# A change to a kernel

A Trainium2 kernel in raw Bass. Each change is traced through the code before it is run; then its result is given, and at the end why.

## The inputs

From the reference program:

~~~python
D_MODEL = 1024
BATCH = 1
SEQ = 512
DEPTH = 1
MEM_LEN = 256
N_MIXERS = 4
GROUP_WIDTH = D_MODEL // N_MIXERS
N_HEADS = 4
HEAD_DIM = GROUP_WIDTH // N_HEADS
GLA_KEY_DIM = HEAD_DIM // 2
GLA_LOWRANK = 16
GLA_GATE_NORM = 16.0
GDN_CONV = 4
CHUNK = 64
ROPE_BASE = 10000.0
XATTN_HEADS = 4
XATTN_HEAD_DIM = D_MODEL // XATTN_HEADS
D_FF = 2816
FFN_CONV = 3
EPS = 1e-6
IN_SPLITS = (
    GROUP_WIDTH, GROUP_WIDTH, GROUP_WIDTH, GROUP_WIDTH,
    GROUP_WIDTH, GROUP_WIDTH, GROUP_WIDTH, N_HEADS, N_HEADS, GROUP_WIDTH,
    N_HEADS * GLA_KEY_DIM, N_HEADS * GLA_KEY_DIM, GROUP_WIDTH, GLA_LOWRANK, GROUP_WIDTH,
    GROUP_WIDTH, GROUP_WIDTH, GROUP_WIDTH, GROUP_WIDTH,
)
IN_WIDTH = sum(IN_SPLITS)
DEPTH_2 = 2
RNN_WIDTH = 1024
RNN_BLOCKS = 16
RNN_CONV = 4
LRU_C = 8.0
NSA_HEADS = 16
NSA_KV_HEADS = 4
HEAD_DIM_2 = 64
GQA_REP = NSA_HEADS // NSA_KV_HEADS
CMP_BLOCK = 32
CMP_STRIDE = 16
CMP_HIDDEN = 128
SLC_BLOCK = 64
SLC_TOPK = 4
WINDOW = 256
Q_CHUNK = 64
SC_CONV = 3
def setup_inputs(seed=0):
    out = dict(first_inputs(seed))
    for name, value in second_inputs(seed + 1).items():
        if name != "x":
            out[name + "_2"] = value
    return out
def setup_inputs(seed=0):
    import zlib
    import numpy as np
    out = dict(_drawn_inputs(seed))
    spreads = {}
    factors = {'gdn_norm_w': 6.518,
     'gla_gk_bias': 8.0,
     'gla_norm_w': 6.05,
     'hgrn_norm_w': 5.979,
     'xattn_norm_w': 8.0,
     'mem_norm_w': 8.0,
     'norm_ffn_post_2': 3.081,
     'lru_b_r_2': 8.0,
     'lru_b_i_2': 7.516,
     'cmp_pe_k_2': 32.809,
     'cmp_pe_v_2': 8.0,
     'sc_conv_b_2': 6.023,
     'ffn_conv_b_2': 3.478,
     'ffn_norm_w': 8.0}
    for name, (base, spread) in spreads.items():
        noise = np.random.default_rng([zlib.crc32(name.encode()), seed]).standard_normal(out[name].shape)
        drawn = base * np.exp(spread * noise) if base else spread * noise
        out[name] = __import__('jax').numpy.asarray(drawn.astype(out[name].dtype))
    for name, factor in factors.items():
        out[name] = (out[name] * factor).astype(out[name].dtype)
    return out
~~~

## The kernel

This version passes the check below. Parts that the changes do not touch are left out, as marked.

~~~python
from contextlib import ExitStack
import numpy as np
import concourse.bass as bass
from concourse import mybir
ALU = mybir.AluOpType
ACT = mybir.ActivationFunctionType
F32 = mybir.dt.float32
F32R = mybir.dt.float32r
U32 = mybir.dt.uint32
I32 = mybir.dt.int32
AX_X = mybir.AxisListType.X
P = 128
T = 512
D = 1024
KT = D // P
MEM = 256
TT = T // P
# ... lines 18 to 20 left out
HD = 64
NQ = 16
NG = 4
# ... lines 24 to 28 left out
RING = 6
HIGH = 3
SLOT_KT = 8
# ... lines 32 to 46 left out
def packed(tables):
    tables = {k: np.ascontiguousarray(v, dtype=np.float32) for k, v in tables.items()}
    at, where = 0, {}
    for k, v in tables.items():
        where[k] = (at, at + v.shape[1])
        at += v.shape[1]
    return np.concatenate(list(tables.values()), axis=1), where
def constants():
    part = np.arange(P)
    tok = np.arange(T)
    c = both = {}
    c["ident"] = np.eye(P)
    c["ones"] = np.ones((P, P))
# ... lines 60 to 62 left out
    c = first = {}
    rot = np.zeros((P, P))
    for d in range(P):
        if d % HD < HD // 2:
            rot[d + HD // 2, d] = -1.0
        else:
            rot[d - HD // 2, d] = 1.0
    c["rotate_half"] = rot
    c["upto"] = (part[:, None] <= part[None, :]) * 1.0
    c["scan_keep"] = np.broadcast_to((tok % P != 0) * 1.0, (P, T))
    freqs = (np.float32(10000.0) ** (-np.arange(0, HD, 2, dtype=np.float32) / HD)).astype(np.float32)
    c["freq"] = freqs[part % (HD // 2)][:, None]
    log_gamma = np.log(1.0 - np.exp2(-5.0 - np.arange(HEADS)))
    rel = tok[None, :] - part[:, None]
    for h in range(HEADS):
        c[f"decay{h}"] = np.where(rel >= 0, np.exp(log_gamma[h] * np.maximum(rel, 0)), 0.0) * HD ** -0.5
    s, t = part[:, None] % 32, np.arange(32)[None, :]
    small = [(s // (2 * b) == t // (2 * b)) & (s % (2 * b) < b) & (t % (2 * b) >= b) for b in LEVELS[:5]]
    c["small_masks"] = np.concatenate([m * 1.0 for m in small + [s == t]], axis=1)
# ... lines 82 to 89 left out
    inv = (np.float32(500000.0) ** (-np.arange(8, dtype=np.float32) / 8)).astype(np.float32)
    ang = (tok[None, :].astype(np.float32) * inv[part % 8][:, None]).astype(np.float32).astype(np.float64)
# ... lines 92 to 104 left out
        forced = (j == 0) | (j == t // HD)
        c[f"block_bias{i}"] = np.where(64 * j <= t, np.where(forced, 1.0e4, 0.0), NEG)
    j, i = np.meshgrid(np.arange(NBLK), np.arange(NBLK), indexing="ij")
    c["earlier"] = np.broadcast_to((i < j).reshape(1, 64) * 1.0, (P, 64))
    return packed(both), packed(first), packed(second)
def level_masks():
    s, t = np.arange(P)[:, None], np.arange(P)[None, :]
    out = [((s // (2 * b) == t // (2 * b)) & (s % (2 * b) < b) & (t % (2 * b) >= b)) for b in LEVELS]
    out.append(s == t)
    return np.stack(out, axis=1).astype(np.float32)
LEVELS = (1, 2, 4, 8, 16, 32, 64)
VECTORS = {
    "mix_norm": KT, "att_norm": KT, "mem_norm": KT, "ffn_norm": KT, "final_norm": KT,
    "gdn_conv": 4 * 6, "gdn_norm": 1, "gla_norm": 1, "hgrn_norm": 1, "gla_bias": 1,
    "a_log": HEADS, "dt_bias": HEADS, "ffn_conv_0": 3 * 2 * FT,
    "mix_pre_0": KT, "mix_post_0": KT, "ffn_pre_0": KT, "ffn_post_0": KT,
    "mix_pre_1": KT, "mix_post_1": KT, "ffn_pre_1": KT, "ffn_post_1": KT,
# ... lines 122 to 124 left out
    "mod_b": 96, "cond": KT, "pe_k": 16, "pe_v": 16,
# ... lines 126 to 130 left out
        self.count += 1
        instruction.then_inc(self.semaphore, 1)
        self.engine.wait_ge(self.semaphore, self.count)
class Kernel:
    def __init__(self, nc, ctx, dram):
# ... lines 136 to 143 stand in the diff
        self.weights_split = ctx.enter_context(nc.semaphore("weights_split"))
        self.next_split = 0
        self.stored = ctx.enter_context(nc.semaphore("stored"))
        self.stage_sems, self.in_use = ctx.enter_context(ExitStack()), []
        self.tiles, self.first_tile = [], {}
        for name, (n_out, kt) in PRODUCTS.items():
            self.first_tile[name] = len(self.tiles)
            for j in range(n_out):
                for k0 in range(0, kt, SLOT_KT):
                    self.tiles.append((name, j, k0, min(SLOT_KT, kt - k0)))
    def sem(self, name):
        self.in_use.append(self.stage_sems.enter_context(self.nc.semaphore(name)))
        return self.in_use[-1]
    def clear_stage_semaphores(self):
        nc, used = self.nc, self.in_use
        with nc.Block() as block:
            @block.gpsimd
            def _(pool):
                for semaphore in used:
                    pool.sem_clear(semaphore)
# ... lines 164 to 169 stand in the diff
    def rounded(self, ap):
        tensor = ap.tensor
        if tensor.name not in self.aliases:
            self.aliases[tensor.name] = self.nc.alloc_sbuf_tensor_at(
                f"rounded_{tensor.name}", list(tensor.shape), F32R, offset=self.place[tensor.name])
        return bass.AP(tensor=self.aliases[tensor.name], offset=ap.offset, ap=ap.ap)
    def const(self, name):
        for table, where in self.tables:
            if name in where:
                a, b = where[name]
                return table[:, a:b]
    def vec(self, name):
        a, b = self.vec_at[name]
        return self.vecs[:, a:b]
    def chunks(self, name):
        return -(-PRODUCTS[name][1] // SLOT_KT)
    def load_weights(self, sp, first, last):
        for i in range(first, min(last, len(self.tiles))):
            name, j, k0, n = self.tiles[i]
            if i >= RING:
                sp.wait_ge(self.weights_used, i - RING + 1)
            sp.dma_start(self.ring[:, i % RING, 0:n, :], self.dram["w_" + name][j, :, k0:k0 + n, :]
                         ).then_inc(self.weights_landed[i % RING], 16)
    def load_ahead(self, sp, name):
        first = self.first_tile[name]
        self.load_weights(sp, first + RING, first + PRODUCTS[name][0] * self.chunks(name) + RING)
    def product_done(self, name, j):
        return self.first_tile[name] + (j + 1) * self.chunks(name)
    def split_weights(self, dve, name, j):
        nc = self.nc
        last = min(self.first_tile[name] + (j + 1) * self.chunks(name) + 2,
                   self.first_tile[{"mix_in": "mix_out", "ab_in": "ab_out"}[name]]
                   if name in ("mix_in", "ab_in") else len(self.tiles))
        for i in range(self.next_split, last):
            n = self.tiles[i][3]
            raw, high = self.ring[:, i % RING, 0:n, :], self.high[:, i % HIGH, 0:n, :]
            dve.wait_ge(self.weights_landed[i % RING], 16 * (i // RING + 1))
            if i >= HIGH:
                dve.wait_ge(self.weights_used, i - HIGH + 1)
            nc.vector.tensor_copy(self.rounded(high), raw).then_inc(self.weights_rounded, 1)
            dve.wait_ge(self.weights_rounded, i + 1)
            nc.vector.tensor_tensor(self.rounded(raw), raw, self.rounded(high), ALU.subtract).then_inc(self.weights_split, 1)
        self.next_split = max(last, self.next_split)
    def product(self, pe, name, rhs, width, evacuated, between=None, inputs_ready=None):
        n_out, kt = PRODUCTS[name]
        i = self.first_tile[name]
        for j in range(n_out):
# ... lines 217 to 219 left out
            for k0 in range(0, kt, SLOT_KT):
                pe.wait_ge(self.weights_split, i + 1)
                n = min(SLOT_KT, kt - k0)
                for k in range(n):
                    if j == 0 and inputs_ready is not None:
                        pe.wait_ge(inputs_ready, k0 + k + 1)
                    w_high = self.rounded(self.high[:, i % HIGH, k, :])
                    w_low = self.rounded(self.ring[:, i % RING, k, :])
# ... lines 228 to 237 left out
def split(k, link, high, value):
    link(k.nc.vector.tensor_copy(k.rounded(high), value))
    return k.nc.vector.tensor_tensor(k.rounded(value), value, k.rounded(high), ALU.subtract)
def prepare(k, name, src, gain, high, low, width=T):
# ... lines 242 to 244 left out
    with nc.Block() as block:
        @block.scalar
        def _(act):
            for j in range(KT):
# ... lines 249 to 252 left out
                nc.scalar.copy(k.rounded(high[:, j, :]), low[:, j, :]).then_inc(rounded, 1)
# ... lines 254 to 265 left out
def add_squares(k, pool, squared, added, width=T):
    nc = k.nc
    for j in range(KT):
# ... lines 269 to 272 left out
        else:
            pool.wait_ge(added, j)
            nc.gpsimd.tensor_tensor(total, total, sq, ALU.add).then_inc(added, 1)
# ... lines 276 to 281 left out
        self.k.nc.tensor.matmul(self.bank, self.k.const("ones"), self.k.sum_sq[:, 0:self.width],
                                start=True, stop=True).then_inc(self.summed, 1)
# ... lines 284 to 291 left out
def boundary(k, name, first_gain, add, gain=None, shift=None, y=None):
    nc = k.nc
    first = Root(k, name + "_a")
# ... lines 295 to 299 left out
    with nc.Block() as block:
# ... lines 301 to 305 left out
                nc.tensor.matmul(total, k.const("ones"), k.squares[:, j % 2, :], start=(j == 0),
                                 stop=(j == KT - 1)).then_inc(summed, 1)
        @block.scalar
        def _(act):
# ... lines 310 to 319 left out
            nc.scalar.activation(k.rstd, total, ACT.Sqrt, bias=k.const("eps"), scale=1.0 / D).then_inc(root, 1)
# ... lines 321 to 325 left out
        def _(dve):
# ... lines 327 to 340 left out
            for j in range(KT + 1):
# ... lines 342 to 344 left out
                if j >= 1:
                    dve.wait_ge(shifted, j)
                    low = k.n_low[:, j - 1, :]
# ... lines 348 to 350 left out
def load_inputs(k):
    nc = k.nc
    loaded = k.sem("inputs_loaded")
    with nc.Block() as block:
        @block.scalar
        def _(act):
            act.dma_start(k.tables[0][0][:], k.dram["consts_0"]).then_inc(loaded, 16)
            act.dma_start(k.tables[1][0][:], k.dram["consts_1"]).then_inc(loaded, 16)
            act.dma_start(k.masks[:], k.dram["masks"]).then_inc(loaded, 16)
            act.dma_start(k.vecs[:], k.dram["vecs"]).then_inc(loaded, 16)
        @block.sync
        def _(sp):
            sp.dma_start(k.h[:], k.dram["x_t"]).then_inc(loaded, 16)
            k.load_weights(sp, 0, RING)
            sp.wait_ge(loaded, 5 * 16)
def load(k, name, pairs):
    nc = k.nc
    loaded = k.sem(name + "_loaded")
    with nc.Block() as block:
        @block.sync
        def _(sp):
            for dst, src in pairs:
                sp.dma_start(dst, k.dram[src]).then_inc(loaded, 16)
# ... lines 374 to 377 left out
    for name, dst, first in (("mem_k", k.mem_k, 6), ("mem_v", k.mem_vt, 8)):
# ... lines 379 to 410 left out
def turn(k, name, groups):
    nc = k.nc
    turned, kept = k.sem(name + "_turned"), k.sem(name + "_kept")
    with nc.Block() as block:
# ... lines 415 to 423 left out
        def _(act):
            for g, (pieces, dst) in enumerate(groups):
                act.wait_ge(turned, g + 1)
                nc.scalar.copy(dst, k.psum[:, g % 4, 0:len(pieces) * P]).then_inc(kept, 1)
class Modulation:
    def __init__(self, k, name, first, n, every=1, lag=2, per=1):
        self.k, self.name, self.first, self.n, self.every, self.lag, self.per = k, name, first, n, every, lag, per
        self.rowed, self.kept, self.summed = (k.sem(f"{name}_{s}") for s in ("mod_rowed", "mod_kept", "mod_summed"))
    def load(self, sp, c):
        if c < self.n:
# ... lines 434 to 436 left out
            sp.dma_start(self.k.mod_w[:, i % 2], self.k.dram["mod_w"][i]).then_inc(self.k.mod_loaded[i % 2], 16)
    def load_beside(self, sp, name):
        k = self.k
        first, per = k.first_tile[name] + RING, k.chunks(name)
# ... lines 441 to 469 left out
    def keep_row(self, act, c):
# ... lines 471 to 475 left out
        self.k.nc.scalar.copy(self.k.mod_row[:, c % 2, :], self.k.psum[:, 4 + c % 2, 0:256]).then_inc(self.kept, 1)
# ... lines 477 to 497 left out
def mixer_projection(k):
# ... lines 499 to 510 left out
    up, x_ready, logs, negs, cum_done = (k.sem("dec_" + s) for s in ("up", "x", "logs", "negs", "cum"))
# ... lines 512 to 518 left out
    low = [k.cum[:, i, :] for i in range(3)]
# ... lines 520 to 524 left out
    with nc.Block() as block:
        @block.sync
        def _(sp):
            sp.dma_start(positions, k.dram["positions"]).then_inc(given, 16)
            sp.dma_start(gla_up[64:96, :], k.dram["gla_up"]).then_inc(given, 16)
            first = k.first_tile[name]
# ... lines 531 to 614 left out
        def _(act):
# ... lines 616 to 625 left out
            def unit_roots():
                act.wait_ge(summed, 1)
                nc.scalar.activation(k.l2[:], k.psum[:, 6, 0:32], ACT.Sqrt, bias=k.const("eps")).then_inc(rooted, 1)
            def misc_keep():
                act.wait_ge(turned, 1)
                nc.scalar.copy(k.misc_tok[:], k.psum[:, 7, :]).then_inc(kept, 1)
# ... lines 632 to 653 left out
            def key_keep(g):
                act.wait_ge(keys_turned, g + 1)
                nc.scalar.copy(k.k_tok[:, 2 * g:2 * g + 2, :], k.psum[:, 4 + g, :]).then_inc(keys_kept, 1)
            def gc_keep():
                act.wait_ge(accumulated, 1)
                nc.scalar.copy(k.gc_tok, k.psum[:, 7, 0:16]).then_inc(gc_kept, 1)
# ... lines 660 to 695 left out
        def _(dve):
            link = Link(dve, steps)
            w = k.vec("gdn_conv")
            def convolve(i):
# ... lines 700 to 703 left out
                for tap in range(1, 4):
                    step = nc.vector.scalar_tensor_tensor(
                        k.z[:, j, :], k.conv_in[:, i, tap:tap + T], w[:, 6 * tap + col:6 * tap + col + 1],
                        k.z[:, j, :], ALU.mult, ALU.add)
# ... lines 708 to 710 left out
            def angles():
# ... lines 712 to 719 left out
                link(nc.vector.tensor_scalar(ang, ang, k.const("freq"), None, ALU.mult))
                link(nc.vector.tensor_scalar(turns, ang, 1.0 / TWO_PI, ROUND, ALU.mult, ALU.add))
                link(nc.vector.tensor_scalar(turns, turns, ROUND, None, ALU.subtract))
                for c in (C1, C2, C3):
                    link(nc.vector.scalar_tensor_tensor(ang, turns, -c, ang, ALU.mult, ALU.add))
# ... lines 725 to 733 left out
            def step_sizes():
                dve.wait_ge(kept, 1)
                link(nc.vector.tensor_tensor(x, k.misc_tok[:, :, 0:HEADS],
                                             k.vec("dt_bias").unsqueeze(1).broadcast_to([P, TT, HEADS]), ALU.add))
                nc.vector.tensor_scalar(pos, x, 0.0, None, ALU.max).then_inc(aready, 1)
            def gate_bias():
                dve.wait_ge(up, 1)
                nc.vector.tensor_scalar(low[0], k.psum[:, 4, :], k.vec("gla_bias"), None, ALU.add
                                        ).then_inc(x_ready, 1)
            def log_gates():
                dve.wait_ge(gates_up, 1)
                dve.wait_ge(aready, 1)
                link(nc.vector.tensor_tensor(pos, pos, ex, ALU.add))
                link(nc.vector.tensor_tensor(pos, pos, k.small[:, 3, 0:HEADS].unsqueeze(1)
                                             .broadcast_to([P, TT, HEADS]), ALU.mult))
                nc.vector.tensor_scalar(g_tok, pos, -1.0, None, ALU.mult).then_inc(gs, 1)
            def log_sigmoids():
                for i in range(3):
                    dve.wait_ge(logs, i + 1)
                    nc.vector.scalar_tensor_tensor(low[i], src[i], 0.0, tmp[i], ALU.min, ALU.subtract
                                                   ).then_inc(negs, 1)
                dve.wait_ge(negs, 3)
                link(nc.vector.tensor_scalar(low[0], low[0], 1.0 / 16.0, None, ALU.mult))
            def accumulate(i):
                nc.vector.tensor_tensor_scan(k.cum[:, i, :], k.const("scan_keep"), low[i], 0.0,
                                             ALU.mult, ALU.add).then_inc(cum_done, 1)
            def limit(h):
                if h == 0:
                    dve.wait_ge(gc_kept, 2)
                dve.wait_ge(rows_up, h + 1)
                dve.wait_ge(rows_risen, h + 1)
                for c in range(TT):
                    i = c * HEADS + h
# ... lines 767 to 773 left out
            def mask(h):
                dve.wait_ge(risen, h + 2)
                tri = k.const("upto").unsqueeze(1).broadcast_to([P, TT, P])
                r = k.ratio[:, h, :].rearrange("p (c x) -> p c x", x=P)
                nc.vector.tensor_tensor(r, r, tri, ALU.mult).then_inc(masked, 1)
            def key_tail():
# ... lines 780 to 782 left out
                nc.vector.tensor_tensor(kt, kt, k.tail.unsqueeze(2).broadcast_to([P, 16, HD]), ALU.mult
# ... lines 784 to 793 left out
            def rotate(i):
# ... lines 795 to 799 left out
                link(nc.vector.tensor_tensor(k.z[:, j, :], k.z[:, j, :], part, ALU.add))
# ... lines 801 to 850 left out
def mixers(k):
# ... lines 852 to 868 left out
    top = len(LEVELS) - 1
# ... lines 870 to 874 left out
    DIAG, BIG, CROSS_A, CROSS_B, VALUES = -1, 5, 6, 7, 8
# ... lines 876 to 892 left out
    with nc.Block() as block:
        @block.sync
        def _(sp):
            sp.wait_ge(nb_used, HEADS * len(LEVELS))
            sp.wait_ge(filled, use_at(2, VALUES) + 1)
            first = k.first_tile["mix_out"]
            k.load_weights(sp, first, first + RING)
        @block.tensor
        def _(pe):
# ... lines 902 to 976 left out
            def small(u, s):
                cum, tq, tk, width, heads = units[u]
# ... lines 979 to 993 left out
            def big(u):
                cum, tq, tk, width, heads = units[u]
# ... lines 996 to 999 left out
                for c in range(TT):
                    for i in range(2):
                        at = c * P + HD * i
# ... lines 1003 to 1014 left out
            def cross(u, s):
                cum, tq, tk, width, heads = units[u]
# ... lines 1017 to 1029 left out
            def values(mixer):
                pe.wait_ge(merged, 4 if mixer == 2 else 12)
                for m in range(2):
                    bank = G0 + m
                    for j in range(TT):
# ... lines 1035 to 1041 left out
                        for s in range(2):
                            h = 2 * m + s
                            v = k.v_tok[:, mixer, j, h * HD:(h + 1) * HD]
                            at, n = ((0, 3 * P), (4 * P, 2 * P), (3 * P, P))[j]
# ... lines 1046 to 1074 left out
            def scan_out(c):
                cols = slice(c * P, (c + 1) * P)
                pe.wait_ge(u_ready, c + 1)
                if c < TT - 1:
                    for h in range(HEADS):
                        at = 256 + (h // 2) * HD
# ... lines 1081 to 1134 left out
            pe.wait_ge(xt_new, HEADS * len(LEVELS))
# ... lines 1136 to 1154 left out
        def _(act):
# ... lines 1156 to 1170 left out
            def ret_keep(m):
                act.wait_ge(ret_mixed, TT * (m + 1))
                nc.scalar.copy(k.o[:, m, :], k.psum[:, G0 + 2 + m, :]).then_inc(ret_kept, 1)
            def q_keep(i):
# ... lines 1175 to 1177 left out
                nc.scalar.copy(k.q_sb[:, i % 2, :], k.psum[:, D0 + i % 2, :]).then_inc(q_kept, 1)
# ... lines 1179 to 1213 left out
            def cross_keep(u, s):
                heads = units[u][4]
                act.wait_ge(filled, use_at(u, s) + 1)
                at, n = (0, 4 * P) if s == CROSS_A else (4 * P, 2 * P)
# ... lines 1218 to 1220 left out
            def values_keep(u):
                act.wait_ge(filled, use_at(u, VALUES) + 1)
                mixer = 2 if u == 0 else 3
                nc.scalar.copy(k.o[:, 2 * mixer:2 * mixer + 2, :], k.psum[:, G0:G0 + 2, :]).then_inc(taken, 1)
# ... lines 1225 to 1247 left out
            def norm_root(a, b):
                act.wait_ge(summed, b)
                nc.scalar.activation(k.rstd[:, 8 * a:8 * b], k.psum[:, G0, 8 * a:8 * b], ACT.Sqrt,
                                     bias=k.const("eps"), scale=1.0 / HD).then_inc(rooted, 1)
            def high_part(i):
                act.wait_ge(valued, i + 1)
                j = norm_order[i]
                nc.scalar.copy(k.rounded(k.mix_high[j]), k.mix_low[j]).then_inc(rounded, 1)
# ... lines 1256 to 1274 left out
            for m in range(2):
                nc.scalar.copy(k.o[:, 2 + m, :], k.psum[:, D0 + 2 + m, :]).then_inc(delta_kept, 1)
# ... lines 1277 to 1323 left out
        def _(dve):
# ... lines 1325 to 1397 left out
            def cross_scale(u):
                cum, tq, tk, width, heads = units[u]
# ... lines 1400 to 1458 left out
            def gate(i):
                j = norm_order[i]
                low = k.mix_low[j]
# ... lines 1462 to 1465 left out
            def norm_value(i):
                low = k.mix_low[norm_order[i]]
                dve.wait_ge(spread, i + 1)
                nc.vector.tensor_tensor(low, low, k.psum[:, G0 + 1 + i % 3, :], ALU.mult).then_inc(valued, 1)
# ... lines 1470 to 1566 left out
def cross_attention(k):
# ... lines 1568 to 1600 left out
    with nc.Block() as block:
# ... lines 1602 to 1641 left out
        def _(act):
# ... lines 1643 to 1647 left out
            for u in range(len(units)):
# ... lines 1649 to 1651 left out
                for h in range(2):
                    nc.scalar.activation(k.scratch[:, u % 4, h * MEM:(h + 1) * MEM],
                                         k.psum[:, u % 3, h * MEM:(h + 1) * MEM], ACT.Exp,
                                         bias=k.small[:, u % 4, h:h + 1], scale=scale,
                                         accum_out=k.small[:, u % 4, 2 + h:3 + h]).then_inc(risen, 1)
# ... lines 1657 to 1660 left out
    with nc.Block() as block:
# ... lines 1662 to 1671 left out
        def _(act):
            for f in range(KT):
                act.wait_ge(mixed, f + 1)
                nc.scalar.copy(k.att_low[:, f, :], k.psum[:, f % 4, :]).then_inc(moved, 1)
# ... lines 1676 to 1681 left out
def ffn_up(k, idx, mod=None):
# ... lines 1683 to 1690 left out
    with nc.Block() as block:
# ... lines 1692 to 1704 left out
        def _(act):
# ... lines 1706 to 1713 left out
            for p in range(FT):
                if p >= 2:
                    act.wait_ge(hid_done, p - 1)
                for s in range(2):
# ... lines 1718 to 1721 left out
                    else:
                        act.wait_ge(k.weights_used, k.product_done(name, j))
                        nc.scalar.copy(x, k.psum[:, j % PRODUCT_BANKS, :]).then_inc(out, 1)
# ... lines 1725 to 1786 left out
def plain_product(k, name, rhs, y):
    nc = k.nc
    out, squared, added = (k.sem(f"{name}_{s}") for s in ("out", "squared", "added"))
    with nc.Block() as block:
# ... lines 1791 to 1797 left out
        def _(act):
            for j in range(KT):
                act.wait_ge(k.weights_used, k.product_done(name, j))
                nc.scalar.copy(y[:, j, :], k.psum[:, j % PRODUCT_BANKS, :]).then_inc(out, 1)
# ... lines 1802 to 1827 left out
def ab_front(k):
# ... lines 1829 to 1832 left out
    gate_turned, gate_kept, spread, hid, pe_kept, acted, spread_hid, up, up_kept = (
        k.sem("af_" + s) for s in ("gate_turned", "gate_kept", "spread", "hid", "pe_kept", "acted", "spread_hid",
# ... lines 1835 to 1859 left out
    with nc.Block() as block:
        @block.sync
        def _(sp):
            sp.dma_start(k.cmp_w2[:], k.dram["cmp_w2"]).then_inc(cmp_in, 16)
            sp.dma_start(cmp_w1, k.dram["cmp_w1"]).then_inc(cmp_in, 16)
            sp.dma_start(k.tables[1][0][:], k.dram["consts_2"]).then_inc(consts_in, 16)
            sp.dma_start(lru_w, k.dram["lru_w"]).then_inc(lru_in, 16)
            k.load_ahead(sp, name)
        @block.tensor
        def _(pe):
# ... lines 1870 to 1875 left out
            def hidden(kind):
                pe.wait_ge(cmp_in, 32)
                pe.wait_ge(spread, NG * (kind + 1))
# ... lines 1879 to 1882 left out
                if kind == 1:
                    pe.wait_ge(gate_kept, 1)
# ... lines 1885 to 1900 left out
            def scores(i):
# ... lines 1902 to 1906 left out
                for h in range(NQ):
                    g, r = h // 4, h % 4
                    at = (4 * (g // 2) + r) * 32
# ... lines 1910 to 1916 left out
            def value_turn(n):
                tile, b = (VS, VW)[n // 2], n % 2
                pe.wait_ge(out, tile + 2)
                for i in range(4):
                    at = (2 * b + i // 2) * P
# ... lines 1922 to 2011 left out
        def _(act):
            link = Link(act, asteps)
            def evacuate(j):
                act.wait_ge(k.weights_used, k.product_done(name, j))
                bank = k.psum[:, j % PRODUCT_BANKS, :]
                if XR <= j < GR:
# ... lines 2018 to 2022 left out
                    nc.scalar.copy(raw[i % 2], bank).then_inc(out, 1)
                elif j == GL:
                    nc.scalar.activation(k.z[:, j, :], bank, ACT.Sigmoid).then_inc(out, 1)
                else:
                    nc.scalar.copy(k.z[:, j, :], bank).then_inc(out, 1)
            def pair_up(kind):
                tile = (KC, VC)[kind]
                act.wait_ge(out, tile + 2)
                for g in range(NG):
                    src = k.z[group_rows(g), tile + g // 2, :]
                    nc.scalar.copy(pairs[0:HD, kind, g, :], src)
                    nc.scalar.copy(pairs[HD:P, kind, g, 0:T - 1], src[:, 1:T]).then_inc(spread, 1)
            def keep_gate():
                act.wait_ge(gate_turned, 1)
                nc.scalar.copy(k.gate_tok[:].rearrange("p c x -> p (c x)"), k.psum[:, 4, :]).then_inc(gate_kept, 1)
            def act_hidden(kind):
                act.wait_ge(pe_kept, kind + 1)
                nc.scalar.activation(cmp_hid[:, kind, :, 0:NCMP],
                                     k.psum[:, (5, 7)[kind], 0:NG * NCMP].rearrange("p (g n) -> p g n", g=NG),
                                     ACT.Gelu_apprx_tanh, bias=k.small[:, kind, 0:1]).then_inc(acted, 1)
            def rise(i):
                act.wait_ge(shifted, i + 1)
                nc.scalar.activation(k.scratch[:, i, :], k.scratch[:, i, :], ACT.Exp, scale=scale
                                     ).then_inc(risen, 1)
            def keep_values(n):
                act.wait_ge(v_turned, n + 1)
                dst = (k.vs_tok, k.vw_tok)[n // 2][:, 2 * (n % 2):2 * (n % 2) + 2, :]
                nc.scalar.copy(dst, k.psum[:, 4 + n, :].rearrange("p (a x) -> p a x", a=2)).then_inc(v_kept, 1)
            def keep_probs(i):
                act.wait_ge(turned, i + 1)
                act.wait_ge(v_turned, 4)
                nc.scalar.copy(k.cmp_pt[:, :, i * P:(i + 1) * P],
                               k.psum[:, 4 + i, :].rearrange("p (g x) -> p g x", g=NG)).then_inc(kept, 1)
# ... lines 2056 to 2074 left out
            def root(i):
                act.wait_ge(sqrt_in, i + 1)
                nc.scalar.activation(lru_t[i], lru_t[i], ACT.Sqrt, bias=k.floor[:, 0:1]).then_inc(rooted, 1)
# ... lines 2078 to 2080 left out
            def high_part(i):
                act.wait_ge(multiplied, i + 1)
                nc.scalar.copy(k.rounded(k.z[:, XR + i, :]), lru_t[i]).then_inc(halved, 1)
# ... lines 2084 to 2138 left out
        def _(dve):
            link = Link(dve, steps)
            def keep_position(kind):
                dve.wait_ge(hid, kind + 1)
                nc.vector.tensor_copy(k.small[:, kind, 0:1], k.psum[:, (6, 4)[kind], 0:1]).then_inc(pe_kept, 1)
            def repeat_hidden():
                dve.wait_ge(acted, 2)
                dve.wait_ge(spread_hid, 1)
                nc.vector.tensor_copy(cmp_hid4, cmp_hid[:, 1].unsqueeze(2).broadcast_to([P, NG, 4, 32])
                                      ).then_inc(spread_hid, 1)
            def keep_up():
                dve.wait_ge(up, 1)
                for g in range(NG):
# ... lines 2152 to 2154 left out
                nc.vector.tensor_copy(k.cmp_v[:], k.psum[:, 6, 0:NG * HD].rearrange("p (g d) -> p g d", g=NG)
                                      ).then_inc(up_kept, 1)
            m, den = k.small[:, 0, 0:NQ], k.small[:, 1, 0:NQ]
            by_n = k.scratch[:, 4, 0:P].rearrange("p (g n) -> p g n", g=NG)
            imp = k.scratch[:, 4, P:P + 32].rearrange("p (g j) -> p g j", g=NG)
            rank = k.scratch[:, 4, P + 32:P + 64].rearrange("p (g j) -> p g j", g=NG)
            above = k.scratch[:, 5, 0:256].rearrange("p (g j i) -> p g j i", g=NG, j=NBLK)
            tied = k.scratch[:, 5, 256:512].rearrange("p (g j i) -> p g j i", g=NG, j=NBLK)
            def take(i):
                if i == 0:
                    dve.wait_ge(consts_in, 16)
                s = k.scratch[:, i, :].rearrange("p (h n) -> p h n", h=NQ)
                dve.wait_ge(scored, i + 1)
                for odd in range(2):
                    nc.vector.tensor_tensor(
                        k.scratch[:, i, :].rearrange("p (g o r n) -> p o g r n", g=2, o=2, r=4)[:, odd],
                        k.psum[:, 4 + 2 * (i % 2) + odd, 0:256].rearrange("p (g r n) -> p g r n", g=2, r=4),
                        k.const(f"cmp_bias{i}").unsqueeze(1).unsqueeze(1).broadcast_to([P, 2, 4, 32]),
                        ALU.add).then_inc(taken, 1)
                dve.wait_ge(taken, 2 * (i + 1))
                link(nc.vector.tensor_reduce(m, s, AX_X, ALU.max))
                nc.vector.tensor_tensor(s, s, m.unsqueeze(2).broadcast_to([P, NQ, 32]), ALU.subtract
                                        ).then_inc(shifted, 1)
            def choose(i):
                s = k.scratch[:, i, :].rearrange("p (h n) -> p h n", h=NQ)
                dve.wait_ge(risen, i + 1)
                link(nc.vector.tensor_tensor(s, s, k.const(f"cmp_seen{i}").unsqueeze(1)
                                             .broadcast_to([P, NQ, 32]), ALU.mult))
                link(nc.vector.tensor_reduce(den, s, AX_X, ALU.add))
                link(nc.vector.tensor_scalar(den, den, 1e-30, None, ALU.max))
                link(nc.vector.reciprocal(den, den))
                link(nc.vector.tensor_tensor(s, s, den.unsqueeze(2).broadcast_to([P, NQ, 32]), ALU.mult))
                link(nc.vector.tensor_reduce(by_n, k.scratch[:, i, :].rearrange("p (g r n) -> p g n r", g=NG, r=4),
                                             AX_X, ALU.add))
                link(nc.vector.tensor_reduce(imp, by_n.rearrange("p g (j x) -> p g j x", x=4), AX_X, ALU.add))
                link(nc.vector.tensor_tensor(imp[:, :, 1:NBLK], imp[:, :, 1:NBLK], by_n[:, :, 3:31:4], ALU.add))
                link(nc.vector.tensor_tensor(imp, imp, k.const(f"block_bias{i}").unsqueeze(1)
                                             .broadcast_to([P, NG, NBLK]), ALU.add))
                mine = imp.unsqueeze(3).broadcast_to([P, NG, NBLK, NBLK])
                other = imp.unsqueeze(2).broadcast_to([P, NG, NBLK, NBLK])
                link(nc.vector.tensor_tensor(above, other, mine, ALU.is_gt))
                link(nc.vector.tensor_tensor(tied, other, mine, ALU.is_equal))
                t3 = k.scratch[:, 5, 256:512].rearrange("p (g x) -> p g x", g=NG)
                link(nc.vector.tensor_tensor(t3, t3, k.const("earlier").unsqueeze(1).broadcast_to([P, NG, 64]),
                                             ALU.mult))
                link(nc.vector.tensor_tensor(k.scratch[:, 5, 0:256], k.scratch[:, 5, 0:256],
                                             k.scratch[:, 5, 256:512], ALU.add))
                link(nc.vector.tensor_reduce(rank, above, AX_X, ALU.add))
                link(nc.vector.tensor_scalar(k.block_bias[:, i, :, :], rank, 3.5, NEG, ALU.is_ge, ALU.mult))
                dve.wait_ge(gate_kept, 1)
                nc.vector.tensor_tensor(
                    s, s, k.gate_tok[:, i, 0:48].rearrange("p (h b) -> p h b", b=3)[:, :, 0:1]
                    .broadcast_to([P, NQ, 32]), ALU.mult).then_inc(gated, 1)
            def turn_part(i):
                bank, tile = k.psum[:, ROT_BANK[i], :], k.z[:, rot_tiles[i], :]
                dve.wait_ge(rot_turned, i + 1)
                nc.vector.tensor_tensor(bank, bank, k.const("rope_sin"), ALU.mult).then_inc(steps, 1)
                link.count += 1
                link(nc.vector.tensor_tensor(tile, tile, k.const("rope_cos"), ALU.mult))
                nc.vector.tensor_tensor(tile, tile, bank, ALU.add).then_inc(rotated, 1)
            def convolve(i):
                dve.wait_ge(out, XR + i + 1)
                w, tile = k.vec("ab_conv"), k.z[:, XR + i, :]
                for back in (1, 2):
                    at = (3 - back) * KT + i
                    link(nc.vector.scalar_tensor_tensor(tile[:, back:T], raw[i % 2][:, 0:T - back], w[:, at:at + 1],
                                                        tile[:, back:T], ALU.mult, ALU.add))
                nc.vector.scalar_tensor_tensor(tile[:, 3:T], raw[i % 2][:, 0:T - 3], w[:, i:i + 1],
                                               tile[:, 3:T], ALU.mult, ALU.add).then_inc(convolved, 1)
            def growth(i):
                dve.wait_ge(risen_t, i + 1)
                nc.vector.scalar_tensor_tensor(lru_t[i], lru_s[i], 1.0, lru_t[i], ALU.add, ALU.mult
                                               ).then_inc(sqrt_in, 1)
            def scan(i):
# ... lines 2229 to 2233 left out
                nc.vector.tensor_tensor_scan(lru_t[i], lru_r[i], x, 0.0, ALU.mult, ALU.add).then_inc(scanned, 1)
# ... lines 2235 to 2239 left out
            nc.vector.memset(k.floor[:], 1e-30).then_inc(steps, 1)
# ... lines 2241 to 2244 left out
            link(nc.vector.tensor_tensor(rate, rate, e, ALU.add))
# ... lines 2246 to 2312 left out
def sparse_attention(k):
# ... lines 2314 to 2321 left out
    def keys(i, b):
        first = 0 if b == 0 else max(0, i - 2)
# ... lines 2324 to 2328 left out
    with nc.Block() as block:
        @block.gpsimd
        def _(pool):
            made = 0
            for a in range(2):
                for i in range(TT):
                    if a:
                        pool.wait_ge(maxed, 2 * (items.index((3, i, 0)) + 1))
                    for s in range(2):
                        w = (i + 1) * P
                        dst = k.sel_bias[s][i]
                        nc.gpsimd.tensor_copy(
                            dst[:, 0:w].rearrange("p (j x) -> p j x", x=HD),
                            k.block_bias[:, i, 2 * a + s, 0:2 * (i + 1)].unsqueeze(2)
                            .broadcast_to([P, 2 * (i + 1), HD])).then_inc(biased, 1)
# ... lines 2344 to 2348 left out
        def _(pe):
            def scores(m):
                p, i, b = items[m]
                first, nk = keys(i, b)
# ... lines 2353 to 2371 left out
            def values(m):
                p, i, b = items[m]
                first, nk = keys(i, b)
# ... lines 2375 to 2403 left out
        def _(dve):
# ... lines 2405 to 2420 left out
            for m, (p, i, b) in enumerate(items):
# ... lines 2422 to 2425 left out
                for s in range(2):
# ... lines 2427 to 2431 left out
                    nc.vector.tensor_tensor_reduce(
                        out=k.rows[:, row(m, s), 0:w], in0=k.psum[:, 2 * (m % 2) + s, 0:w], in1=bias,
                        scale=-scale, scalar=3e38, op0=ALU.add, op1=ALU.min,
# ... lines 2435 to 2442 left out
        def _(act):
            def keep(m):
# ... lines 2445 to 2449 left out
                nc.scalar.copy(k.pt[:, 2 * (m % PTS):2 * (m % PTS) + 2, 0:w], k.psum[:, 4:6, 0:w]
                               ).then_inc(kept, 1)
            def move(p):
                act.wait_ge(mixed, 8 * (p + 1))
                nc.scalar.copy(k.ab_low[:, p, :], k.psum[:, 6 + p % 2, :]).then_inc(moved, 1)
# ... lines 2455 to 2467 left out
def short_conv_mixer(k):
    nc = k.nc
    out, padded, steps, done = (k.sem("sc_" + s) for s in ("out", "padded", "steps", "done"))
    with nc.Block() as block:
# ... lines 2472 to 2478 left out
        def _(act):
            for j in range(3 * KT):
# ... lines 2481 to 2483 left out
                nc.scalar.copy(k.scratch[:, j % 6, :], k.psum[:, j % PRODUCT_BANKS, :]).then_inc(out, 1)
        @block.vector
        def _(dve):
# ... lines 2487 to 2491 left out
            for i in range(KT):
# ... lines 2493 to 2499 left out
                link(nc.vector.tensor_scalar(dst, src[:, 0:T], w[:, i:i + 1], b[:, i:i + 1],
                                             ALU.mult, ALU.add))
                for tap in (1, 2):
                    link(nc.vector.scalar_tensor_tensor(dst, src[:, tap:tap + T],
                                                        w[:, KT * tap + i:KT * tap + i + 1], dst,
                                                        ALU.mult, ALU.add))
# ... lines 2506 to 2510 left out
def store_output(k):
    nc = k.nc
    stored = k.stored
    with nc.Block() as block:
        @block.sync
        def _(sp):
            sp.dma_start(k.dram["out"], k.h[:]).then_inc(stored, 16)
            sp.wait_ge(stored, 16)
def build(nc, dram, wheres, vec_at):
    with ExitStack() as ctx:
# ... lines 2521 to 2538 stand in the diff
            k.tables.append((k.sb("consts_1", [P, dram["consts_1"].shape[1]], ctx=first), wheres[1]))
            k.masks = k.sb("masks", [P, len(LEVELS) + 1, P], ctx=first)
            load_inputs(k)
            condition(k)
            prepare(k, "mix_norm", k.h, k.vec("mix_norm"), k.n, k.n_low)
            with ExitStack() as a:
                k.z = k.sb("z1", [P, 31, T], ctx=a)
                with ExitStack() as b:
                    k.conv_in = room[:, :].rearrange("p (a x) -> p a x", x=T + 3)
                    k.k_tok = k.sb("k_tok", [P, TT, 256], ctx=b)
                    k.misc_tok = k.sb("misc_tok", [P, TT, P], ctx=b)
                    k.cum = k.sb("cum", [P, 3, T], ctx=b)
                    k.qg = k.sb("qg", [P, 2, T], ctx=b)
                    k.ratio = k.sb("ratio", [P, HEADS, T], ctx=b)
# ... lines 2553 to 2562 left out
                    idle = k.ring[:, :, :, :].rearrange("p a b x -> p (a b x)")
# ... lines 2564 to 2567 left out
                    idle = k.high[:, :, :, :].rearrange("p a b x -> p (a b x)")
# ... lines 2569 to 2611 left out
            k.mod_row = k.sb("mod_row_d", [P, 2, 256], ctx=a)
            ffn_up(k, 0, Modulation(k, "up_0", 22, 13, every=2, lag=2))
            k.mod_w = k.n[:, :, :].rearrange("p (s a) x -> p s (a x)", s=2).rearrange(
                "p s (r x) -> p s r x", x=256)
            residual_product(k, "down_0", k.hidden, mod=Modulation(k, "down_0", 35, 13, lag=2, per=2))
        boundary(k, "ab_norm", k.vec("final_norm"), False, mod_part(k, 0, 1), mod_part(k, 0, 0))
        with ExitStack() as a:
            k.tables.append((k.sb("consts_2", [P, dram["consts_2"].shape[1]], ctx=a), wheres[2]))
            k.z = k.sb("z2", [P, 37, T], ctx=a)
            k.ab_low = k.sb("ab_low", [P, KT, T], ctx=a)
            k.cmp_k = k.sb("cmp_k", [P, 2, 32], ctx=a)
            k.cmp_v = k.sb("cmp_v", [P, NG, HD], ctx=a)
            k.block_bias = k.sb("block_bias", [P, TT, NG, NBLK], ctx=a)
            k.gate_tok = k.sb("gate_tok", [P, TT, P], ctx=a)
            k.cmp_w2 = k.sb("cmp_w2", [P, 2, HD], ctx=a)
            k.vs_tok = k.z[:, KC:KC + 2, :].rearrange("p a (b x) -> p (a b) x", x=256)
            k.vw_tok = k.z[:, VC:VC + 2, :].rearrange("p a (b x) -> p (a b) x", x=256)
            k.cmp_pt = k.z[:, VS:VS + 4, :]
            ab_front(k)
            idle = k.high[:, :, :, :].rearrange("p a b x -> p (a b x)")
            per = TT * (TT + 1) // 2 * P
            k.sel_bias = [[idle[:, a * per + i * (i + 1) // 2 * P:a * per + (i + 1) * (i + 2) // 2 * P]
# ... lines 2634 to 2665 left out
def ffn_buffers(k, ctx, idx, tiles=FT):
# ... lines 2667 to 2671 left out
def tiled(w):
    kk, n = w.shape
    if n % P:
        w = np.concatenate([w, np.zeros((kk, P - n % P), w.dtype)], axis=1)
# ... lines 2676 to 2679 left out
def laid_out(x, mem, positions, mix_norm_w, w_in, gdn_conv_w, gdn_a_log, gdn_dt_bias, gdn_norm_w,
# ... lines 2681 to 2692 left out
    a["masks"] = level_masks()
# ... lines 2694 to 2696 left out
    a["positions"] = np.ascontiguousarray(np.broadcast_to(positions, (P, T)))
# ... lines 2698 to 2738 left out
        np.stack([w[0].reshape(16, P, P) for w in (cmp_wk1_2, cmp_wv1_2)]).transpose(2, 0, 1, 3))
# ... lines 2740 to 2759 left out
    at, vec_at = 0, {}
# ... lines 2761 to 2766 left out
def program(nc, arrays, wheres, vec_at):
    dram = {name: nc.dram_tensor("in_" + name, v.shape, mybir.dt.from_np(v.dtype), kind="ExternalInput").ap()
            for name, v in arrays.items()}
    dram["out"] = nc.dram_tensor("out_t", (P, KT, T), F32, kind="ExternalOutput").ap()
# ... lines 2771 to 2780 left out
~~~

## The check

Each version is built for the chip and then run in the instruction-level simulator with its race detector on. The run must end, and the outputs must be finite and agree with the reference within bounds. A version can fail by a data race, a semaphore race, a deadlock, NaN or inf, wrong values, a read of memory that it has not written, or a refusal by the build. The simulator fills memory that was never written with NaN and refuses most reads of bytes that still belong to an earlier tile.

## Change 1, to the kernel above

~~~diff
--- before.py
+++ after.py
@@ -136,8 +136,6 @@
         self.nc, self.ctx, self.dram = nc, ctx, dram
         self.place, self.aliases = {}, {}
         self.psum = ctx.enter_context(nc.psum_tensor("psum", [P, BANKS, T], F32))
-        self.ring = self.sb("ring", [P, RING, SLOT_KT, P])
-        self.high = self.sb("high", [P, HIGH, SLOT_KT, P])
         self.weights_landed = [ctx.enter_context(nc.semaphore(f"weights_landed{s}")) for s in range(RING)]
         self.weights_used = ctx.enter_context(nc.semaphore("weights_used"))
         self.weights_rounded = ctx.enter_context(nc.semaphore("weights_rounded"))
@@ -164,6 +162,10 @@
         self.stage_sems.close()
         self.in_use = []
     def sb(self, name, shape, dtype=F32, ctx=None):
+        line, size = 2048, 4 * int(np.prod(shape[1:]))
+        gap = -self.nc.sbuf_base % (line if size >= line else 4)
+        if gap:
+            (ctx or self.ctx).enter_context(self.nc.sbuf_tensor(f"before_{name}", [P, gap // 4], dtype))
         tensor = (ctx or self.ctx).enter_context(self.nc.sbuf_tensor(name, shape, dtype))
         self.place[tensor.name] = self.nc.sbuf_base - 4 * int(np.prod(shape[1:]))
         return tensor
@@ -2521,18 +2523,20 @@
         k = Kernel(nc, ctx, dram)
         k.vec_at = vec_at
         k.tables = [(k.sb("consts_0", [P, dram["consts_0"].shape[1]]), wheres[0])]
-        k.vecs = k.sb("vecs", [P, dram["vecs"].shape[1]])
+        k.cond = k.sb("cond", [P, KT])
+        k.floor = k.sb("floor", [P, 1])
+        k.small = k.sb("small", [P, 4, 16])
+        k.ring = k.sb("ring", [P, RING, SLOT_KT, P])
+        k.high = k.sb("high", [P, HIGH, SLOT_KT, P])
         k.h = k.sb("h", [P, KT, T])
         k.n = k.sb("n", [P, KT, T])
         k.n_low = k.sb("n_low", [P, KT, T])
         k.sum_sq = k.sb("sum_sq", [P, T])
         k.rstd = k.sb("rstd", [P, T])[:]
-        k.small = k.sb("small", [P, 4, 16])
         room = k.sb("scratch", [P, 6 * (T + 3)])
         k.scratch = room[:, 0:6 * T].rearrange("p (a x) -> p a x", x=T)
         k.squares = k.scratch[:, 0:2, :]
-        k.cond = k.sb("cond", [P, KT])
-        k.floor = k.sb("floor", [P, 1])
+        k.vecs = k.sb("vecs", [P, dram["vecs"].shape[1]])
         k.mod_cols = k.sb("mod_cols", [P, 96])
         k.mod_loaded = [ctx.enter_context(nc.semaphore(f"mod_loaded{i}")) for i in range(2)]
         with ExitStack() as first:
~~~

### Trace

1. Hunks in order.
 - `Kernel.__init__`: the `self.ring` and `self.high` allocations go.
 - `sb`: it computes `gap`, allocates a pad `before_{name}`, and aligns any tensor of 2048 bytes or more per partition to 2048, smaller ones to 4.
 - `build`: `cond`, `floor`, `small`, `ring` and `high` now follow `consts_0`; `vecs` moves behind `scratch`. No semaphore, PSUM bank, engine instruction or loop bound changes.

2. Is `k.ring` or `k.high` read before it exists? The printed part of `__init__` builds semaphores and `self.tiles` and reads neither. The first printed reader is `load_weights(sp, 0, RING)` in `load_inputs(k)`, after both assignments. The same holds for `k.vecs`, which `load_inputs` fills. Names are in place in time.

3. Does `rounded` still alias the right bytes? `self.place[tensor.name] = self.nc.sbuf_base - 4 * prod` is taken after the tensor is allocated, so the pad lies below the recorded offset. For `ring`, base after minus 24576 is its start. The pad enters the same `ExitStack` just ahead of its tensor and leaves just after it, keeping stack order. The alias holds.

4. Are the pads legal and unread? `gap` is a multiple of 4 as long as the base is, so `gap // 4` words come to `gap` bytes. No instruction names a `before_` tensor, so its unwritten bytes reach no operand.

5. Does the padding fit? The Trainium skill's SBUF page gives 224 KiB per partition, about 208 KiB usable after the DMA scratch: 212992 bytes. Permanent tensors, offsets from an aligned base:
 - `consts_0` has at least `ident` and `ones`, 1024 bytes; `cond` 32, `floor` 4, `small` 256. The end is at least 1316, so `ring` starts at 2048 at the earliest.
 - `ring` 6·8·128·4 = 24576, to 26624; `high` 12288, to 38912.
 - `h`, `n`, `n_low` 16384 each, to 88064; `sum_sq` and `rstd` 2048 each, to 92160.
 - `scratch` 6·515·4 = 12360, to 104520, which is 72 past a line.

6. `vecs`: printed entries sum to 40+24+4+8+132+64+96+8+32 = 408 words. Left-out entries must include `ab_conv` (indices of 8 through `(3 - back) * KT + i`, about 32 words), the short convolution's 24 weights and 8 biases, and vectors for the inputs `lru_b_r_2`, `lru_b_i_2` and `ffn_conv_b_2`. The second FFN presumably has a convolution like `ffn_conv_0`, 132 words. That is very likely over 512 words, so `vecs` counts as large and starts at 106496, a 1976-byte pad. With at least 2048 bytes plus `mod_cols` 384 the end is at least 108928, and the next large tensor starts at 110592.

7. First mixer stage, inside `first`, `a`, `b`:
 - `consts_1` holds `rotate_half` 128, `upto` 128, `scan_keep` 512, `freq` 1, four `decay` of 512, `small_masks` 6·32: 3009 words, 12036 bytes. 110592 + 12036 = 122628.
 - `masks` aligns to 122880 at the earliest and takes 8·128·4 = 4096, to at least 126976.
 - `z1` 31·2048 = 63488, to 190464.
 - `k_tok` 4096, to 194560; `misc_tok` 2048, to 196608; `cum` 6144, to 202752; `qg` 4096, to 206848; `ratio` 4·2048 = 8192, to 215040.
 The end is at least 2048 over 212992, before anything allocated in the left-out lines after `ratio`.

8. Would a smaller `vecs` save it? Under 2048 bytes it starts at 104520. With only the 408 printed words, `vecs` and `mod_cols` end at 106536, `consts_1` starts at 108544 and ends at 120580, `masks` starts at 120832 at the earliest, and `ratio` ends at 212992 at the earliest. Even that impossible minimum leaves nothing for later tensors.

9. Did the old layout fit? Without pads: 1316 + 36864 + 49152 + 4096 + 12360 + about 2500 + 384 + 12036 + 4096 + 63488 + 24576 is about 210900. That is some 2 KiB under the limit, consistent with the code reusing `idle` parts of `ring` and `high`. The new pads (about 700, 1976 and up to 1.9 KiB more) exceed that room.

10. Second stage as a cross-check: `consts_2` contains `rope_cos` and `rope_sin`, over 4096 bytes with the biases. From 110592 it pushes `z2` to at least 116736. Then `z2` 75776, `ab_low` 16384, 1792 of small tensors, a 256 pad, `gate_tok` 2048 and `cmp_w2` 512 end at 213504. This stage is over as well.

11. Weighing: ordering and semaphores are untouched, and aliasing closes through `place`. The fault met first is allocation in the first mixer stage, at `ratio` or thereabouts, during the build. The uncertainty is the builder's exact capacity and the left-out `VECTORS` entries. The forecast is a refusal for lack of SBUF space.

Verdict before the run: the build refuses it (chance of passing: 27 in 100).

### Result

The version was refused by the build.

~~~text
AssertionError: ran out of SBUF while allocating tensor ratio (dt.float32[128, 4, 512]); need 8192B, have 4064B (base=225280, top=229344)
  line 2781, in kernel: program(nc, arrays, wheres, vec_at)
  line 2775, in program: return build(nc, dram, wheres, vec_at)
  line 2556, in build: k.ratio = k.sb("ratio", [P, HEADS, T], ctx=b)
  line 169, in sb: tensor = (ctx or self.ctx).enter_context(self.nc.sbuf_tensor(name, shape, dtype))
~~~

## Why change 1 failed

Another version passed the same check. Against the failing version (the hunks that bear on the fault; 2 others are left out):

~~~diff
--- before.py
+++ after.py
@@ -69,7 +69,6 @@
             rot[d - HD // 2, d] = 1.0
     c["rotate_half"] = rot
     c["upto"] = (part[:, None] <= part[None, :]) * 1.0
-    c["scan_keep"] = np.broadcast_to((tok % P != 0) * 1.0, (P, T))
     freqs = (np.float32(10000.0) ** (-np.arange(0, HD, 2, dtype=np.float32) / HD)).astype(np.float32)
     c["freq"] = freqs[part % (HD // 2)][:, None]
     log_gamma = np.log(1.0 - np.exp2(-5.0 - np.arange(HEADS)))
@@ -110,7 +109,6 @@
 def level_masks():
     s, t = np.arange(P)[:, None], np.arange(P)[None, :]
     out = [((s // (2 * b) == t // (2 * b)) & (s % (2 * b) < b) & (t % (2 * b) >= b)) for b in LEVELS]
-    out.append(s == t)
     return np.stack(out, axis=1).astype(np.float32)
 LEVELS = (1, 2, 4, 8, 16, 32, 64)
 VECTORS = {
@@ -163,7 +161,7 @@
         self.in_use = []
     def sb(self, name, shape, dtype=F32, ctx=None):
         line, size = 2048, 4 * int(np.prod(shape[1:]))
-        gap = -self.nc.sbuf_base % (line if size >= line else 4)
+        gap = -self.nc.sbuf_base % line if size % line == 0 else 0
         if gap:
             (ctx or self.ctx).enter_context(self.nc.sbuf_tensor(f"before_{name}", [P, gap // 4], dtype))
         tensor = (ctx or self.ctx).enter_context(self.nc.sbuf_tensor(name, shape, dtype))
@@ -757,8 +755,11 @@
                 dve.wait_ge(negs, 3)
                 link(nc.vector.tensor_scalar(low[0], low[0], 1.0 / 16.0, None, ALU.mult))
             def accumulate(i):
-                nc.vector.tensor_tensor_scan(k.cum[:, i, :], k.const("scan_keep"), low[i], 0.0,
-                                             ALU.mult, ALU.add).then_inc(cum_done, 1)
+                for c in range(TT):
+                    at = slice(c * P, (c + 1) * P)
+                    last = nc.vector.tensor_tensor_scan(k.cum[:, i, at], k.const("ones"), low[i][:, at], 0.0,
+                                                        ALU.mult, ALU.add)
+                last.then_inc(cum_done, 1)
             def limit(h):
                 if h == 0:
                     dve.wait_ge(gc_kept, 2)
@@ -2541,7 +2543,7 @@
         k.mod_loaded = [ctx.enter_context(nc.semaphore(f"mod_loaded{i}")) for i in range(2)]
         with ExitStack() as first:
             k.tables.append((k.sb("consts_1", [P, dram["consts_1"].shape[1]], ctx=first), wheres[1]))
-            k.masks = k.sb("masks", [P, len(LEVELS) + 1, P], ctx=first)
+            k.masks = k.sb("masks", [P, len(LEVELS), P], ctx=first)
             load_inputs(k)
             condition(k)
             prepare(k, "mix_norm", k.h, k.vec("mix_norm"), k.n, k.n_low)
@@ -2621,12 +2623,12 @@
         boundary(k, "ab_norm", k.vec("final_norm"), False, mod_part(k, 0, 1), mod_part(k, 0, 0))
         with ExitStack() as a:
             k.tables.append((k.sb("consts_2", [P, dram["consts_2"].shape[1]], ctx=a), wheres[2]))
+            k.cmp_v = k.sb("cmp_v", [P, NG, HD], ctx=a)
             k.z = k.sb("z2", [P, 37, T], ctx=a)
             k.ab_low = k.sb("ab_low", [P, KT, T], ctx=a)
             k.cmp_k = k.sb("cmp_k", [P, 2, 32], ctx=a)
-            k.cmp_v = k.sb("cmp_v", [P, NG, HD], ctx=a)
             k.block_bias = k.sb("block_bias", [P, TT, NG, NBLK], ctx=a)
-            k.gate_tok = k.sb("gate_tok", [P, TT, P], ctx=a)
+            k.gate_tok = k.sb("gate_tok", [P, TT, 3 * NQ], ctx=a)
             k.cmp_w2 = k.sb("cmp_w2", [P, 2, HD], ctx=a)
             k.vs_tok = k.z[:, KC:KC + 2, :].rearrange("p a (b x) -> p (a b) x", x=256)
             k.vw_tok = k.z[:, VC:VC + 2, :].rearrange("p a (b x) -> p (a b) x", x=256)
~~~

The build ran out of SBUF at `k.ratio = k.sb("ratio", [P, HEADS, T], ctx=b)`. The message decides the case: `base=225280`, `top=229344`, 4064 bytes left, 8192 needed, so 4128 too few.

The growth comes from the new lines in `sb`. `gap = -self.nc.sbuf_base % (line if size >= line else 4)` pads every tensor of 2048 bytes or more up to a 2048-byte line, even one whose size is not whole lines. `consts_1` (at least 12036 bytes) is such a tensor. `scratch` (12360) ends off a line, so the next large tensor pays a pad. The earlier kernel's `sb` had no padding.

From `z1` to `ratio` every tensor is whole lines, so `ratio` starts on a multiple of 2048. It fits only at or below 221152. Two lines lower is 221184, 32 bytes too high, so three lines (6144 bytes) had to be saved.

The repair pads only if `size % line == 0`, which removes the pads before odd-sized tensors. It drops `scan_keep` (2048 bytes) and one mask (512). Four scans per row over `ones`, each restarted from 0.0, replace the zeros of `scan_keep`. The space is really freed: a cure.

On a chip. The build refuses this version, so no program exists and nothing reaches a chip.

The trace in hindsight. The forecast was right. Step 7 decided it: whole-line padding pushes `ratio` past the end, and the message names `ratio`.

Steps 5 to 8 recount correctly, but as lower bounds from an unprinted starting address. The message's base is 225280, against 206848 in step 7: 18432 more. How much of that is start offset is not shown.

Step 6 guessed at left-out `VECTORS` entries. Step 9 rested on "about 2500" for `vecs` and on lower bounds, so its "some 2 KiB under the limit" is unproven.

Step 10's overflow in the second stage was not run. The passing version builds there, with `cmp_v` ahead of `z2` and `gate_tok` cut from 2048 to 768 bytes.

The doubt about capacity is settled only in part: the message's top is 229344, where step 5 has 212992 counted from a start that is not printed, so only the shortfall at `ratio`, 4128 bytes, is certain.

To carry over. When a change aligns buffers in a nearly full SBUF, add up each live stage's tensors with every pad, and look first at tensors whose size is not a whole number of lines.
